# A change to a kernel

A Trainium2 kernel in raw Bass. Each change is traced through the code before it is run; then its result is given, and at the end why.

## The inputs

From the reference program:

~~~python
D_MODEL = 1024
BATCH = 1
SEQ = 512
DEPTH = 1
DEC_BATCH = 1
DEC_SEQ = 32
PAST_LEN = 1024
CHUNK = 64
N_META = 16
CONV_CH = 512
CONV_WIDTH = 31
SB_HEADS = 8
SB_HEAD_DIM = 64
SB_WIDTH = SB_HEADS * SB_HEAD_DIM
MIX_WIDTH = CONV_CH + SB_WIDTH
IN_WIDTH = 2 * CONV_CH + 3 * SB_WIDTH
Q_BLOCK = 128
N_GROUPS = 4
EXPERTS_PER_GROUP = 8
N_EXPERTS = N_GROUPS * EXPERTS_PER_GROUP
TOP_K = 2
D_EXPERT = 256
EPS = 1e-6
kernel_name = 'hymba_conformer_stickbreak_hmoe_stream'
_drawn_inputs = setup_inputs
def setup_inputs(seed: int = 0) -> dict:
    key = jax.random.key(seed)
    ks = jax.random.split(key, 24)
    f32 = jnp.float32
    nrm = lambda k, shape, s: jax.random.normal(k, shape, f32) * s
    return {
        'x_prompt': nrm(ks[0], (BATCH, SEQ, D_MODEL), 1.0),
        'x_sample': nrm(ks[1], (DEC_BATCH, DEC_SEQ, D_MODEL), 1.0),
        'cache_k': nrm(ks[2], (DEPTH, DEC_BATCH, PAST_LEN, SB_HEADS, SB_HEAD_DIM), 1.0),
        'cache_v': nrm(ks[3], (DEPTH, DEC_BATCH, PAST_LEN, SB_HEADS, SB_HEAD_DIM), 1.0),
        'cache_conv': nrm(ks[4], (DEPTH, DEC_BATCH, CONV_WIDTH - 1, CONV_CH), 0.5),
        'meta_tokens': nrm(ks[5], (N_META, D_MODEL), 1.0),
        'g_mix': 1.0 + nrm(ks[6], (DEPTH, D_MODEL), 0.02),
        'w_in': nrm(ks[7], (DEPTH, D_MODEL, IN_WIDTH), D_MODEL ** -0.5),
        'conv_w': nrm(ks[8], (DEPTH, CONV_WIDTH, CONV_CH), CONV_WIDTH ** -0.5),
        'conv_b': nrm(ks[9], (DEPTH, CONV_CH), 0.02),
        'conv_ln_g': 1.0 + nrm(ks[10], (DEPTH, CONV_CH), 0.02),
        'conv_ln_b': nrm(ks[11], (DEPTH, CONV_CH), 0.02),
        'g_sb': 1.0 + nrm(ks[12], (DEPTH, SB_WIDTH), 0.02),
        'w_out': nrm(ks[13], (DEPTH, MIX_WIDTH, D_MODEL), MIX_WIDTH ** -0.5),
        'g_ffn': 1.0 + nrm(ks[14], (DEPTH, D_MODEL), 0.02),
        'w_router_group': nrm(ks[15], (DEPTH, D_MODEL, N_GROUPS), D_MODEL ** -0.5),
        'b_router_group': nrm(ks[16], (DEPTH, N_GROUPS), 0.01),
        'w_router_expert': nrm(ks[17], (DEPTH, D_MODEL, N_EXPERTS), D_MODEL ** -0.5),
        'b_router_expert': nrm(ks[18], (DEPTH, N_EXPERTS), 0.01),
        'w_expert_in': nrm(ks[19], (DEPTH, N_EXPERTS, D_MODEL, 2 * D_EXPERT), D_MODEL ** -0.5),
        'w_expert_out': nrm(ks[20], (DEPTH, N_EXPERTS, D_EXPERT, D_MODEL), D_EXPERT ** -0.5),
        'g_final': 1.0 + nrm(ks[21], (D_MODEL,), 0.02),
    }
def setup_inputs(seed=0):
    import zlib
    import numpy as np
    out = dict(_drawn_inputs(seed))
    spreads = {}
    factors = {'conv_ln_b': 3.663,
     'g_ffn': 2.726,
     'b_router_group': 8.0,
     'b_router_expert': 4.091,
     'g_final': 2.749}
    for name, (base, spread) in spreads.items():
        noise = np.random.default_rng([zlib.crc32(name.encode()), seed]).standard_normal(out[name].shape)
        drawn = base * np.exp(spread * noise) if base else spread * noise
        out[name] = __import__('jax').numpy.asarray(drawn.astype(out[name].dtype))
    for name, factor in factors.items():
        out[name] = (out[name] * factor).astype(out[name].dtype)
    return out
~~~

## The kernel

This version passes the check below. Parts that the changes do not touch are left out, as marked.

~~~python
from contextlib import ExitStack
import concourse.bass as bass
from concourse import mybir
ALU = mybir.AluOpType
ACT = mybir.ActivationFunctionType
AX = mybir.AxisListType
F32 = mybir.dt.float32
F32R = mybir.dt.float32r
BF16 = mybir.dt.bfloat16
I32 = mybir.dt.int32
U32 = mybir.dt.uint32
P = 128
D = 1024
KD = D // P
CC = 512
NI = CC // P
HEADS, HD = 8, 64
META, SEQ, TS, PAST = 16, 512, 32, 1024
TP = META + SEQ
S0 = TP + 16
COLS = S0 + TS
HALF = COLS // 2
ROWS = [P, P, P, P, COLS - 4 * P]
NC = len(ROWS)
TAPS = 31
HIST = TAPS - 1
UW = HIST + TP + HIST + TS
US = HIST + TP
EPS = 1e-6
NEG = -1.0e30
ZCLAMP = 30.0
NG, EPG, NE, FE = 4, 8, 32, 256
TILE = 64
NTILE = COLS // TILE
BIGF = 65536.0
PAIRS = NE // 2
RING = 3
TAPS_EARLY = (13, 13, 13, 50)
TAPS_STEP = 2
LN_STEP = 24
LAG = 5
POOL_ADDS = (0,)
POOL_NORMS = (0, 1)
WSLOTS = 6
WARM = 12
HSLOTS = 3
MORE_TURNED, MORE_XT, MORE_GU, MORE_SIL, MORE_ACT, MORE_ACT_TURNED, MORE_ACT_T, MORE_ROWS, MORE_SCALED = range(1, 10)
MORE = MORE_SCALED
def build(nc, x_prompt, x_sample, cache_k, cache_v, cache_conv, meta, g_mix, w_in, conv_w, conv_b,
          ln_g, ln_b, g_sb, w_out, g_ffn, w_rg, b_rg, w_re, b_re, w_ei, w_eo, g_fin,
          y_p, y_s, nk_p, nv_p, ncv_p, nk_s, nv_s, ncv_s):
    with ExitStack() as ctx:
        def sb(name, shape, dt=F32):
            return ctx.enter_context(nc.sbuf_tensor(name, shape, dt))
        def sem(name):
            return ctx.enter_context(nc.semaphore(name))
        ps = ctx.enter_context(nc.psum_tensor("ps", [P, 8, 512], F32))
        x = sb("x", [P, NC, D])
        def sb_rounded(name, cols):
            with nc.sbuf_tensor(name, [P, cols], F32R) as t:
                return t
        low_r = sb_rounded("low_r", 4608)
        low = sb("low", [P, 14256])
        cw_r = sb_rounded("cw_r", 4608 + 1024 * HSLOTS)
        cw = sb("cw", [P, 8192])
        big_r = sb_rounded("big_r", 1024 * WSLOTS)
        big = sb("big", [P, 4 * 6144])
        lowf = low[:, :]
        ht = lowf[:, 0:4608].rearrange("p (k t) -> p k t", k=KD)
        qk = lowf[:, 4608:9216].rearrange("p (k t) -> p k t", k=KD)
        vflat = lowf[:, 9216:11776]
        v = vflat.rearrange("p (c n) -> p c n", c=NC)
        uflat = lowf[:, 11776:14256]
# ... lines 74 to 83 left out
        cwt = sb("cwt", [P, NI, TAPS])
        stat = sb("stat", [P, 48])
        stat_o = sb("stat_o", [P, NC * HEADS])
        nhalf = sb("nhalf", [P, 1])
# ... lines 88 to 95 left out
        def part(lo, n):
            return big[:, lo:lo + n]
        win = [part(s * 1024, 1024).rearrange("p (k n) -> p k n", k=KD) for s in range(WSLOTS)]
        wv = part(6144, 4096).rearrange("p (k n) -> p k n", k=KD)
# ... lines 100 to 125 left out
        osq = part(10752, NC * CC).rearrange("p (c n) -> p c n", c=NC)
        h2 = [vflat[:, 0:1024], uflat[:, 0:1024]]
        gff = uflat[:, 1024:2048]
        sq2 = vflat[:, 1024:2048]
        wrt = vflat[:, 2048:2048 + KD * (NG + NE)].rearrange("p (k n) -> p k n", k=KD)
# ... lines 131 to 139 left out
        GU_BANK = (2, 3, 7)
# ... lines 141 to 146 left out
        def late(lo, n):
            return cw[:, 3072 + lo:3072 + lo + n]
        def early(lo, n):
            return rest[:, 1672 + lo:1672 + lo + n]
# ... lines 151 to 185 left out
        h2_dram = nc.dram_tensor("h2_dram", (COLS, D), F32, kind="Internal").ap()
        tab_dram = nc.dram_tensor("tab_dram", (COLS * NE, 4), F32, kind="Internal").ap()
        y_dram = nc.dram_tensor("y_dram", (2 * COLS, D), F32, kind="Internal").ap()
# ... lines 189 to 202 left out
        dve_chain = sem("dve_chain")
        var_ready = sem("var_ready")
        rstd_ready = sem("rstd_ready")
# ... lines 206 to 252 left out
        res_done = sem("res_done")
        x2_ready = sem("x2_ready")
        ssq2_ready = sem("ssq2_ready")
        h2_ready = sem("h2_ready")
        h2_turned = sem("h2_turned")
        h2t_ready = sem("h2t_ready")
        logit_done = sem("logit_done")
        h2_stored = [sem(f"h2_stored{b}") for b in range(2)]
# ... lines 261 to 311 left out
        ROOTS_BEFORE = NC + 2 + NC
        N_CONST = 16
        EARLY_CONST = 9
# ... lines 315 to 334 left out
        NS = len(steps)
# ... lines 336 to 344 left out
        def pair_loop(eng, step, tail=0):
            for g in range(RING):
                step(g, g, 0)
            rounds = (PAIRS - tail) // RING
            with eng.Fori(1, rounds) as n:
                for s in range(RING):
                    step(n * RING + s, s, n)
            for g in range(rounds * RING, PAIRS):
                step(g, g % RING, g // RING)
        def peeled(g):
            return isinstance(g, int)
        def by_partition(t, k):
            return t.rearrange("p (q k) -> p k q", k=k)
        def each_further_tile(eng, tile, before=lambda: None):
            eng.wait_ge(ent_ready, 1)
            most = eng.value_load(cnt[0:1, NE:NE + 1], min_val=0, max_val=COLS)
# ... lines 361 to 372 left out
        def _(sp):
# ... lines 374 to 381 left out
            def load_x(c):
                lo = P * c - META
                sp.dma_start(x[:, c, :], xp[lo:lo + P]).then_inc(x_loaded[c], 16)
# ... lines 385 to 434 left out
            sp.dma_start(wrt[:, :, NG:], w_re[0].rearrange("(p k) n -> p k n", p=P)).then_inc(router_loaded, 16)
            sp.dma_start(gff, g_ffn[0:1].broadcast_to([P, D])).then_inc(router_loaded, 16)
            sp.dma_start(bias36[:, 0:NG], b_rg[0:1].broadcast_to([P, NG])).then_inc(router_loaded, 16)
            sp.dma_start(bias36[:, NG:], b_re[0:1].broadcast_to([P, NE])).then_inc(router_loaded, 16)
            def load_wi(g, s, half):
                q = 2 * s + half
                if not peeled(g) or g >= RING:
                    sp.wait_ge(gu_done, g - RING + 1)
                e = bass.ds(g * 2 + half, 1)
                sp.dma_start(wi[q], w_ei[0, e].rearrange("a (p k) n -> p (a k) n", p=P)).then_inc(wi_loaded[q], 16)
            def load_wo(g, s):
                if not peeled(g) or g >= RING:
                    sp.wait_ge(y_done, g - RING + 1)
                for half in range(2):
                    q = 2 * s + half
                    e = bass.ds(g * 2 + half, 1)
                    sp.dma_start(wo[q], w_eo[0, e].rearrange("a (p k) n -> p (a k) n", p=P)).then_inc(wo_loaded[q], 16)
            load_wi(0, 0, 0)
            load_wi(0, 0, 1)
            for c in range(NC):
                if c == 4:
                    sp.wait_ge(res_done, NC)
                    load_wi(2, 2, 0)
                sp.wait_ge(h2_ready, c + 1)
                sp.dma_start(h2_dram[P * c:P * c + ROWS[c], :], h2[c % 2][0:ROWS[c], :]).then_inc(h2_stored[c % 2], 16)
                if c == 0:
                    load_wo(0, 0)
# ... lines 462 to 465 left out
            sp.wait_ge(logit_done, NC)
            sp.wait_ge(h2_stored[0], 16 * 3)
            sp.wait_ge(gathered[0], 16)
            load_wi(2, 2, 1)
            sp.wait_ge(h2_stored[1], 16 * 2)
            sp.wait_ge(tab_ready, 2)
            load_wo(2, 2)
            def step(g, s):
                load_wi(g, s, 0)
                load_wi(g, s, 1)
                load_wo(g, s)
# ... lines 477 to 485 left out
            def more(n, e, t):
                sp.wait_ge(more_free, n + 1)
                sp.dma_start(more_tab, tab_dram[bass.ds(t * (TILE * NE), TILE * NE), :].rearrange(
                    "(s m) f -> s m f", m=NE)[:, bass.ds((e % 2) * PAIRS + e // 2, 1), :].rearrange(
                    "s m f -> s (m f)")).then_inc(more_loaded, 16)
                sp.dma_start(wi[0], w_ei[0, bass.ds(e, 1)].rearrange("a (p k) n -> p (a k) n", p=P)).then_inc(more_loaded, 16)
                sp.dma_start(wo[0], w_eo[0, bass.ds(e, 1)].rearrange("a (p k) n -> p (a k) n", p=P)).then_inc(more_loaded, 16)
# ... lines 493 to 502 left out
            for c in range(NC):
                if c in POOL_NORMS:
                    sp.wait_ge(yo2_ready, POOL_NORMS.index(c) + 1)
                else:
                    sp.wait_ge(yo_ready, c + 1 - sum(q < c for q in POOL_NORMS))
                if c == 0:
                    sp.dma_start(y_p[0, 0:P - META], yo[c][META:P, :]).then_inc(yo_stored, 16)
# ... lines 510 to 516 left out
        def _(pool):
            done = [0]
            def const(ins):
                done[0] += 1
                ins.then_inc(const_ready, 1)
            def settled():
                pool.wait_ge(const_ready, done[0])
# ... lines 524 to 535 left out
            def keep(t, op, mult, fill=0.0):
                const(pool.affine_select(out=t, in_=t, pattern=[[-mult, P]], compare_op=op, fill=fill,
                                         base=0, channel_multiplier=mult))
# ... lines 539 to 545 left out
            def root(t):
                roots[0] += 1
                pool.wait_ge(var_ready, roots[0])
                pool.tensor_tensor(t, t, nhalf[0:t.shape[0], :].broadcast_to(list(t.shape)), ALU.pow).then_inc(rstd_ready, 1)
            for c in range(NC):
                root(stat[0:ROWS[c], 24 + c:25 + c])
# ... lines 552 to 554 left out
            def lower(j):
                slot = win[j % WSLOTS]
                pool.wait_ge(w_hi_ready, j + 1)
                pool.tensor_tensor(w_lo[j % WSLOTS], slot, w_hi[j % HSLOTS].bitcast(F32), ALU.subtract).then_inc(w_lo_ready, 1)
# ... lines 559 to 613 left out
            pool.wait_ge(res_done, 1)
            def iota(out, pattern, base=0, by_partition=0):
                pool.iota(out, pattern, base=base, channel_multiplier=by_partition,
                          allow_small_or_imprecise_dtypes=True).then_inc(zero_ready, 1)
# ... lines 618 to 632 left out
            pool.wait_ge(tab_ready, 1)
            pool.wait_ge(h2_stored[0], 16 * 3)
            pool.wait_ge(h2_stored[1], 16 * 2)
            pool.wait_ge(zero_ready, EARLY_CONST + 3)
            def gather(g, s):
                if not peeled(g) or g >= RING:
                    pool.wait_ge(xg_turned, g - RING + 1)
                pool.tensor_copy(idx[s], tab[:, bass.ds(g, 1), 0:1].rearrange("p a f -> p (a f)")).then_inc(idx_ready, 1)
                pool.wait_ge(idx_ready, g + 1)
                pool.sem_inc(pool_passed, 1)
                pool.indirect_dma_start(
                    out=xg[s], out_offset=None, in_=h2_dram,
                    in_offset=bass.IndirectOffsetOnAxis(ap=idx[s].bitcast(U32), axis=0),
                    bounds_check=COLS - 1, oob_is_err=False).then_inc(gathered[s], 16)
            def gates(g, s):
                if not peeled(g) or g >= RING:
                    pool.wait_ge(yg_ready, g - RING + 1)
                if peeled(g) and g == 0:
                    pool.wait_ge(tab_ready, 2)
                pool.tensor_copy(gat[s], tab[:, bass.ds(g, 1), 2:3].rearrange("p a f -> p (a f)")).then_inc(gat_ready, 1)
            def scatter(g, s, n):
                if not peeled(g) or g >= RING:
                    pool.wait_ge(scattered[s], n * 16)
                pool.tensor_copy(oidx[s], tab[:, bass.ds(g, 1), 1:2].rearrange("p a f -> p (a f)")).then_inc(oidx_ready, 1)
                pool.wait_ge(oidx_ready, g + 1)
                pool.wait_ge(yg_ready, g + 1)
                pool.sem_inc(pool_passed, 1)
                pool.indirect_dma_start(
                    out=y_dram, out_offset=bass.IndirectOffsetOnAxis(ap=oidx[s].bitcast(U32), axis=0),
                    in_=yg[s], in_offset=None, bounds_check=2 * COLS - 1,
                    oob_is_err=False).then_inc(scattered[s], 16)
            def step(g, s, n):
                gather(g, s)
                gates(g - LAG + RING, (s - LAG) % RING)
                scatter(g - LAG, (s - LAG) % RING, n - 2 if s < LAG - RING else n - 1)
# ... lines 668 to 686 left out
            def more(n, e, t):
# ... lines 688 to 704 left out
                pool.sem_inc(more_free, 1)
            def table():
                pool.memset(fill, BIGF).then_inc(pool_chain, 1)
                pool.wait_ge(pool_chain, 3)
                pool.dma_start(tab_dram.rearrange("(p r) f -> p (r f)", p=P), fill).then_inc(tab_filled, 16)
                pool.wait_ge(tab_filled, 16)
                for k in range(2):
                    for c in range(NC):
                        w = ROWS[c]
                        pool.indirect_dma_start(
                            out=tab_dram, out_offset=bass.IndirectOffsetOnAxis(ap=adr[k][0:w, c:c + 1].bitcast(U32), axis=0),
                            in_=ent[k][0:w, c, :], in_offset=None, bounds_check=COLS * NE - 1,
                            oob_is_err=False).then_inc(tab_stored, 16)
                pool.wait_ge(tab_stored, 16 * 2 * NC)
                pool.sem_inc(more_free, 1)
            each_further_tile(pool, more, table)
            pool.sem_inc(experts_done, 1)
            def scale_out(c):
                pool.wait_ge(scaled, POOL_NORMS.index(c) + 1)
                pool.wait_ge(gfn_loaded, 16)
                pool.tensor_tensor(yo[c], yo[c], gfn, ALU.mult).then_inc(yo2_ready, 1)
# ... lines 726 to 736 left out
        def _(pe):
# ... lines 738 to 740 left out
            def turn_input(c):
                w = ROWS[c]
                pe.wait_ge(h_ready, c + 1)
                if c >= 2:
                    pe.wait_ge(ht_ready, c - 1)
                pt = ps[:, 2 * (c % 2):2 * (c % 2) + 2, :].rearrange("p b (k t) -> p (b k) t", t=P)
                for k in range(KD):
                    mm = pe.transpose(pt[:, k, 0:w], h1[c % 2][0:w, P * k:P * k + P], ident[0:w, 0:w])
                mm.then_inc(h_turned, 1)
# ... lines 750 to 879 left out
            def mean():
                pe.wait_ge(o_ready, max(ended[0], ended[1]))
                pe.wait_ge(ln_summed, NI - 1)
                for half in range(2):
                    mm = pe.matmul(ps[:, 6 + half, 0:HALF], nones[:, :], lnt[:, HALF * half:HALF * half + HALF],
                                   start=True, stop=True)
                mm.then_inc(mean_done, 1)
            def variance():
                pe.wait_ge(ln_summed, 2 * (NI - 1))
                for half in range(2):
                    mm = pe.matmul(ps[:, 6 + half, 0:HALF], nones[:, :], lnr[:, HALF * half:HALF * half + HALF],
                                   start=True, stop=True)
                mm.then_inc(var_done, 1)
# ... lines 893 to 922 left out
            pe.wait_ge(o_ready, 2 + HEADS)
            def project(c, ks, ns=range(2)):
                w = ROWS[c]
                if w < P:
                    for k in ks:
                        for n in ns:
                            mm = pe.matmul(ps[w * n:w * n + w, 4 + n, :], mixt[:, k, P * c:P * c + w],
                                           wout[:, k, 512 * n:512 * n + 512], start=k == 0, stop=k == KD - 1,
                                           skip_group_check=True)
                    mm.then_inc(res_done, 1)
                    return
                for n in ns:
                    for k in ks:
                        mm = pe.matmul(ps[0:w, 4 + 2 * (c % 2) + n, :], mixt[:, k, P * c:P * c + w],
                                       wout[:, k, 512 * n:512 * n + 512], start=k == 0, stop=k == KD - 1,
                                       skip_group_check=True)
                if ks.stop == KD and ns.stop == 2:
                    mm.then_inc(res_done, 1)
            project(0, range(NI))
# ... lines 942 to 952 left out
            def turn_h2(c):
                w = ROWS[c]
                pe.wait_ge(h2_ready, c + 1)
                if c >= 1:
                    pe.wait_ge(h2t_ready, c)
                else:
                    pe.wait_ge(co_ready, 2)
                pt = ps[:, 0:2, :].rearrange("p b (k t) -> p (b k) t", t=P)
                for k in range(KD):
                    mm = pe.transpose(pt[:, k, 0:w], h2[c % 2][0:w, P * k:P * k + P], ident[0:w, 0:w])
                mm.then_inc(h2_turned, 1)
            def logits(c):
                if c == 0:
                    pe.wait_ge(router_loaded, 16 * 5)
                    pe.wait_ge(mixb_ready, NC)
                if c >= 2:
                    pe.wait_ge(at_ready, c - 1)
                w = ROWS[c]
                pe.wait_ge(h2t_ready, c + 1)
                for k in range(KD):
                    mm = pe.matmul(ps[0:w, 2 + c % 2, 0:36], h2t[:, k, P * c:P * c + w], wrt[:, k, :],
                                   start=k == 0, stop=k == KD - 1, skip_group_check=True)
                mm.then_inc(logit_done, 1)
            def positions(c):
                w = ROWS[c]
                pe.wait_ge(picks_ready, c + 1)
                for a in range(c + 1):
                    r = ROWS[a]
                    mm = pe.matmul(ps[0:w, 2 + c % 2, 64:64 + NE], (tril if a == c else onesb)[0:r, 0:w],
                                   mb[0:r, NE * a:NE * a + NE], start=a == 0, stop=a == c, skip_group_check=True)
                mm.then_inc(pos_done, 1)
            def totals():
                pe.wait_ge(x2_ready, NC + 1)
                for c in range(NC):
                    w = ROWS[c]
                    mm = pe.matmul(ps[:, 5, 0:NE], onesb[0:w, :], mb[0:w, NE * c:NE * c + NE],
                                   start=c == 0, stop=c == NC - 1, skip_group_check=True)
                mm.then_inc(pos_done, 1)
            def table(c):
                w = ROWS[c]
                pe.wait_ge(places_ready, c + 1)
                pe.wait_ge(entries_ready, c + 1)
                if c == 0:
                    pe.wait_ge(x2_ready, 4)
                for half in range(2):
                    for k in range(2):
                        mm = pe.matmul(ps[TILE * half:TILE * half + TILE, 6, 0:2 * PAIRS], place[c][0:w, k, :],
                                       entry[c][0:w, k].rearrange("p f (g h) -> p h f g", h=2)[:, half],
                                       start=k == 0 and c == 0, stop=k == 1 and c == NC - 1, skip_group_check=True)
                if c == NC - 1:
                    mm.then_inc(tab_summed, 1)
            def gate_table():
                pe.wait_ge(gentry_ready, NC)
                for c in range(NC):
                    w = ROWS[c]
                    for half in range(2):
                        for k in range(2):
                            mm = pe.matmul(ps[TILE * half:TILE * half + TILE, 7, 0:PAIRS], place[c][0:w, k, :],
                                           gentry[c][0:w, k].rearrange("p (g h) -> p h g", h=2)[:, half],
                                           start=k == 0 and c == 0, stop=k == 1 and c == NC - 1, skip_group_check=True)
                mm.then_inc(gates_summed, 1)
            def busy(n):
                for _ in range(n):
                    pe.matmul(ps[:, 7, 0:P], ident[:, :], ident[:, :], start=True, stop=True)
            project(0, range(NI, KD))
            project(1, range(NI, KD))
            turn_h2(0)
            pe.wait_ge(x2_ready, 1)
            project(2, range(KD), range(1))
            logits(0)
            turn_h2(1)
            project(2, range(KD), range(1, 2))
            logits(1)
            pe.wait_ge(x2_ready, 2)
            project(3, range(KD), range(1))
            turn_h2(2)
            positions(0)
            project(3, range(KD), range(1, 2))
            positions(1)
            logits(2)
            pe.wait_ge(x2_ready, 3)
            project(4, range(KD))
            turn_h2(3)
            positions(2)
            logits(3)
            turn_h2(4)
            positions(3)
            logits(4)
            pe.wait_ge(x2_ready, 4)
            for c in range(3):
                table(c)
            busy(4)
            positions(4)
            totals()
            table(3)
            table(4)
            busy(WARM)
            gate_table()
            def turn(g, s, n):
                pe.wait_ge(gathered[s], n * 16 + 16)
                if not peeled(g) or g >= 1:
                    pe.wait_ge(xt_ready, g)
                for k in range(KD):
                    mm = pe.transpose(ps[:, k // 4, P * (k % 4):P * (k % 4) + P], xg[s][:, P * k:P * k + P], ident[:, :])
                mm.then_inc(xg_turned, 1)
            def gate_up(g, s, n):
                for half in range(2):
                    pe.wait_ge(wi_loaded[2 * s + half], n * 16 + 16)
                pe.wait_ge(xt_ready, g + 1)
                if peeled(g) and g == 2:
                    pe.wait_ge(tab_ready, 2)
                if not peeled(g) or g >= RING:
                    pe.wait_ge(act_ready, g - RING + 1)
                for k in range(KD):
                    for half in range(2):
                        mm = pe.matmul(ps[TILE * half:TILE * half + TILE, GU_BANK[s], :],
                                       xt[s][:, k, TILE * half:TILE * half + TILE], wi[2 * s + half][:, k, :],
                                       start=k == 0, stop=k == KD - 1, skip_group_check=True)
                mm.then_inc(gu_done, 1)
            def turn_act(g):
                pe.wait_ge(act_ready, g + 1)
                if not peeled(g) or g >= 1:
                    pe.wait_ge(act_t_ready, g)
                for k in range(2):
                    mm = pe.transpose(ps[:, 6, P * k:P * k + P], gact[:, P * k:P * k + P], ident[:, :])
                mm.then_inc(act_turned, 1)
# ... lines 1079 to 1094 left out
            def step(g, s, n):
                gate_up(g, s, n)
                if not (peeled(g) and g == PAIRS - 1):
                    turn(g + 1, (s + 1) % RING, n if s + 1 < RING else n + 1)
                turn_act(g)
                down(g, s, n)
# ... lines 1101 to 1130 left out
        def _(act):
            def square_sum(out, src, acc):
                return act.activation(out, src, ACT.Square, accum_out=acc)
            def sumsq_input(c):
                w = ROWS[c]
                act.wait_ge(x_loaded[c], 32 if c in (0, 4) else 16)
                if c >= 1:
                    act.wait_ge(ssq_ready, c)
                square_sum(sq1[0:w, :], x[0:w, c, :], stat[0:w, c:c + 1]).then_inc(ssq_ready, 1)
            def copy_v(c):
                w = ROWS[c]
                act.wait_ge(v_done, c + 1)
                if w == P:
                    act.copy(v[0:w, c, :], ps[0:w, 4 + c % 2, :]).then_inc(v_ready, 1)
                    return
                for n in range(2):
                    act.copy(v[0:w, c, CC // 2 * n:CC // 2 * n + CC // 2], ps[w * n:w * n + w, 4 + n, 0:CC // 2]).then_inc(v_ready, 1)
# ... lines 1148 to 1157 left out
            def upper(j):
                act.wait_ge(win_loaded[j % WSLOTS], 16 * (j // WSLOTS + 1))
                if j >= HSLOTS:
                    act.wait_ge(proj_done, j - HSLOTS + 1)
                act.copy(w_hi[j % HSLOTS], win[j % WSLOTS]).then_inc(w_hi_ready, 1)
# ... lines 1163 to 1187 left out
            def weights(s):
                st = steps[s]
                (r0, r1), n = st["rows"], st["n"]
                act.wait_ge(zr_ready, s + 1)
                if s >= 3:
                    act.wait_ge(av_done, s - 2)
                act.activation(wt[s % 3][r0:r1, 0:n], ps[r0:r1, s % 4, 0:n], ACT.Exp).then_inc(w_ready, 1)
# ... lines 1195 to 1228 left out
            def copy_h2t(c):
                w = ROWS[c]
                act.wait_ge(h2_turned, c + 1)
                act.copy(h2t[:, :, P * c:P * c + w],
                         ps[:, 0:2, :].rearrange("p b (k t) -> p (b k) t", t=P)[:, :, 0:w]).then_inc(h2t_ready, 1)
            def sumsq_x2(c):
                w = ROWS[c]
                act.wait_ge(x2_ready, c + 1)
                if c >= 1:
                    act.wait_ge(ssq2_ready, c)
                if w == P:
                    square_sum(sq2[0:w, :], x[0:w, c, :], stat[0:w, 8 + c:9 + c]).then_inc(ssq2_ready, 1)
                    return
                square_sum(sq2[0:w, 0:512], x[0:w, c, 0:512], stat[0:w, 8 + c:9 + c]).then_inc(ssq2_ready, 1)
                act.wait_ge(x2_ready, NC + 1)
                square_sum(sq2[0:w, 512:1024], x[0:w, c, 512:1024], stat[0:w, 45:46]).then_inc(ssq2_ready, 1)
            act.preload_act_table_set("natural_log_exp_and_others")
            sumsq_x2(0)
# ... lines 1247 to 1259 left out
            def silu(g, s):
                act.wait_ge(gu_done, g + 1)
                if not peeled(g) or g >= 1:
                    act.wait_ge(act_turned, g)
                act.activation(gact.rearrange("p (k q) -> p k q", k=2), by_partition(ps[:, GU_BANK[s], 0:FE], 2),
                               ACT.Silu).then_inc(sil_ready, 1)
            def gated_rows(g, s, n):
                act.wait_ge(y_done, g + 1)
                act.wait_ge(gat_ready, g + 1)
                if not peeled(g) or g >= RING:
                    act.wait_ge(scattered[s], n * 16)
                act.activation(yg[s].rearrange("p (m n) -> p m n", m=2), ps[:, 4:6, :],
                               ACT.Copy, scale=gat[s]).then_inc(yg_ready, 1)
            def step(g, s, n):
                silu(g, s)
                gated_rows(g, s, n)
            pair_loop(act, step, tail=1)
            def more(n, e, t):
                act.wait_ge(more_chain, n * MORE + MORE_GU)
                act.activation(gact[0:TILE, :].rearrange("p (k q) -> p k q", k=2), by_partition(ps[0:TILE, 2, 0:FE], 2),
                               ACT.Silu).then_inc(more_chain, 1)
                act.wait_ge(more_chain, n * MORE + MORE_ROWS)
                act.activation(yg[0][0:TILE].rearrange("p (m n) -> p m n", m=2), ps[0:TILE, 4:6, :], ACT.Copy,
                               scale=more_tab[:, 2:3]).then_inc(more_chain, 1)
            each_further_tile(act, more)
            for c in range(NC):
                w = ROWS[c]
                act.wait_ge(sum_ready, c + 1)
                if c >= 1:
                    act.wait_ge(ssq3_ready, c)
                square_sum(sq3[0:w, :], x[0:w, c, :], stat[0:w, 16 + c:17 + c]).then_inc(ssq3_ready, 1)
                if c - 1 in POOL_NORMS:
                    act.wait_ge(rstd_ready, ROOTS_BEFORE + c)
                    act.activation(yo[c - 1], x[:, c - 1, :], ACT.Copy, scale=stat[:, 39 + c:40 + c]).then_inc(scaled, 1)
        @block.vector
        def _(dve):
            chain = [0]
            rooted = [0]
            def halves(t):
                return t.rearrange("p (a t) -> p a t", a=2)
            def link(ins):
                chain[0] += 1
                ins.then_inc(dve_chain, 1)
                dve.wait_ge(dve_chain, chain[0])
            def rstd(dst, src, scale):
                dve.tensor_scalar(dst, src, scale, EPS, ALU.mult, ALU.add).then_inc(var_ready, 1)
                rooted[0] += 1
                dve.wait_ge(rstd_ready, rooted[0])
            def scale_input(c):
                w = ROWS[c]
                dve.wait_ge(ssq_ready, c + 1)
                rstd(stat[0:w, 24 + c:25 + c], stat[0:w, c:c + 1], 1.0 / D)
                if c >= 2:
                    dve.wait_ge(h_turned, c - 1)
                dve.tensor_scalar(h1[c % 2][0:w, :], x[0:w, c, :], stat[0:w, 24 + c:25 + c], None,
                                  ALU.mult).then_inc(h_ready, 1)
            def copy_ht(c):
                w = ROWS[c]
                dve.wait_ge(h_turned, c + 1)
                pt = ps[:, 2 * (c % 2):2 * (c % 2) + 2, :].rearrange("p b (k t) -> p (b k) t", t=P)
                dve.tensor_tensor(ht[:, :, P * c:P * c + w], pt[:, :, 0:w],
                                  vt[:, 0:KD].unsqueeze(2).broadcast_to([P, KD, w]), ALU.mult).then_inc(ht_ready, 1)
# ... lines 1322 to 1337 left out
            def tap(i, j):
                if j == 0:
                    link(dve.tensor_scalar(conv[:, i, :], u[:, i, 0:CW], cwt[:, i, 0:1], None, ALU.mult))
                else:
                    link(dve.scalar_tensor_tensor(conv[:, i, :], u[:, i, j:j + CW], cwt[:, i, j:j + 1],
                                                  conv[:, i, :], ALU.mult, ALU.add))
                if j == TAPS - 1:
                    for dst, src in ((yc[:, i, 0:TP], conv[:, i, 0:TP]), (yc[:, i, S0:COLS], conv[:, i, US:US + TS])):
                        dve.tensor_scalar(dst, src, vt[:, 8 + i:9 + i], None, ALU.add).then_inc(yc_ready, 1)
            CW = UW - HIST
            taps = [(i, j) for i in range(NI) for j in range(TAPS)]
# ... lines 1349 to 1359 left out
            def deviation(i):
                if i == 0:
                    dve.wait_ge(mean_done, 1)
                    dve.wait_ge(yc_ready, 2 * NI)
                dve.scalar_tensor_tensor(halves(yc[:, i, :]), ps[:, 6:8, 0:HALF], 1.0 / CC,
                                         halves(yc[:, i, :]), ALU.mult, ALU.add).then_inc(dev_ready, 1)
            def variances():
                dve.wait_ge(var_done, 1)
                dve.tensor_scalar(halves(lnv), ps[:, 6:8, 0:HALF], -1.0 / CC, EPS, ALU.mult, ALU.add).then_inc(lnv_ready, 1)
            def refine(j):
                if j == 0:
                    dve.wait_ge(lnr_done, 1)
                    dve.wait_ge(lnv_ready, 1)
                    link(dve.tensor_tensor(lnt, lnr, lnr, ALU.mult))
                elif j == 1:
                    link(dve.tensor_tensor(lnt, lnt, lnv, ALU.mult))
                elif j == 2:
                    link(dve.tensor_scalar(lnt, lnt, -0.5, 1.5, ALU.mult, ALU.add))
                else:
                    link(dve.tensor_tensor(lnr, lnr, lnt, ALU.mult))
                    dve.wait_ge(dev_ready, NI)
            def normed(i):
                dve.tensor_tensor(yc[:, i, :], yc[:, i, :], lnr, ALU.mult).then_inc(norm_ready, 1)
            def clamp(s):
                st = steps[s]
                (r0, r1), n = st["rows"], st["n"]
                dve.wait_ge(z_ready, s + 1)
                if s >= 3:
                    dve.wait_ge(el_ready, s - 2)
                dve.tensor_scalar(za[s % 3][r0:r1, 0:n], ps[r0:r1, s % 4, 0:n], ZCLAMP, None, ALU.min).then_inc(zc_ready, 1)
            def softplus(s):
                st = steps[s]
                (r0, r1), n = st["rows"], st["n"]
                dve.wait_ge(l_done, s + 1)
                if s >= 3:
                    dve.wait_ge(zr_ready, s - 2)
                    dve.wait_ge(cs_ready, sums[s - 3])
                dve.tensor_tensor(el[s % 3][r0:r1, 0:n], ps[r0:r1, s % 4, 0:n], za[s % 3][r0:r1, 0:n],
                                  ALU.max).then_inc(el_ready, 1)
            def unit_out(s):
                st = steps[s]
                if not st["last"]:
                    return
                dve.wait_ge(av_done, s + 1)
                o = ps[:, unit_bank(st["unit"]), :]
# ... lines 1405 to 1430 left out
            q = 0
            for lo, w, cc in ((0, P, slice(0, 4)), (0, 64, slice(4, 5))):
                k = cc.stop - cc.start
                link(dve.tensor_tensor(osq[0:w, cc, :], ot[0:w, cc, :], ot[0:w, cc, :], ALU.mult))
                st8 = stat_o[0:w, q:q + k * HEADS]
                link(dve.tensor_reduce(st8, osq[0:w, cc, :].rearrange("p c (h d) -> p (c h) d", d=HD), AX.X, ALU.add))
                rstd(st8, st8, 1.0 / HD)
                o4 = ot[0:w, cc, :].rearrange("p c (h d) -> p (c h) d", d=HD)
                ins = dve.tensor_tensor(o4, o4, st8.unsqueeze(2).broadcast_to([w, k * HEADS, HD]), ALU.mult)
                q += k * HEADS
                if q < NC * HEADS:
                    link(ins)
                else:
                    ins.then_inc(onorm_ready, 1)
            for c in range(NC):
                w = ROWS[c]
                dve.wait_ge(o_turned, c + 1)
                dve.tensor_tensor(mixt[:, NI:2 * NI, P * c:P * c + w],
                                  ps[:, 2 + c % 2, :].rearrange("p (i t) -> p i t", i=NI)[:, :, 0:w],
                                  vt[:, 20:24].unsqueeze(2).broadcast_to([P, NI, w]), ALU.mult).then_inc(mixb_ready, 1)
            def wide(t, n):
                return t.unsqueeze(2).broadcast_to([P, NC, n])
            def c3(t):
                return t.rearrange("p (c n) -> p c n", c=NC)
            def residual(c):
                w = ROWS[c]
                dve.wait_ge(res_done, c + 1)
                if w == P:
                    dve.tensor_tensor(x[0:w, c, :].rearrange("p (a n) -> p a n", a=2), x[0:w, c, :].rearrange("p (a n) -> p a n", a=2),
                                      ps[0:w, 4 + 2 * (c % 2):6 + 2 * (c % 2), :], ALU.add).then_inc(x2_ready, 1)
                else:
                    for n in range(2):
                        cols = slice(512 * n, 512 * n + 512)
                        dve.tensor_tensor(x[0:w, c, cols], x[0:w, c, cols], ps[w * n:w * n + w, 4 + n, :], ALU.add).then_inc(x2_ready, 1)
            def normed_h2(c):
                w = ROWS[c]
                dve.wait_ge(ssq2_ready, c + 1)
                if w == P:
                    rstd(stat[0:w, 32 + c:33 + c], stat[0:w, 8 + c:9 + c], 1.0 / D)
                else:
                    link(dve.tensor_scalar(stat[0:w, 8 + c:9 + c], stat[0:w, 8 + c:9 + c], 1.0 / D, EPS, ALU.mult, ALU.add))
                    dve.wait_ge(ssq2_ready, c + 2)
                    dve.scalar_tensor_tensor(stat[0:w, 32 + c:33 + c], stat[0:w, 45:46], 1.0 / D, stat[0:w, 8 + c:9 + c],
                                             ALU.mult, ALU.add).then_inc(var_ready, 1)
                    rooted[0] += 1
                    dve.wait_ge(rstd_ready, rooted[0])
                if c >= 2:
                    dve.wait_ge(h2_turned, c - 1)
                    dve.wait_ge(h2_stored[c % 2], 16 * (c // 2))
                dve.scalar_tensor_tensor(h2[c % 2][0:w, :].rearrange("p (k q) -> p k q", k=KD), by_partition(x[0:w, c, :], KD),
                                         stat[0:w, 32 + c:33 + c], by_partition(gff[0:w, :], KD),
                                         ALU.mult, ALU.mult).then_inc(h2_ready, 1)
            def choose(c):
                w = ROWS[c]
                lgg, lge = lg[0:w, c, 0:NG], lg[0:w, c, NG:NG + NE]
                dve.wait_ge(logit_done, c + 1)
                link(dve.tensor_tensor(lg[0:w, c, :], ps[0:w, 2 + c % 2, 0:36], bias36[0:w, :], ALU.add))
                link(dve.tensor_reduce(gmax[0:w, c:c + 1], lgg, AX.X, ALU.max))
                link(dve.scalar_tensor_tensor(gscore[0:w], lgg, gmax[0:w, c:c + 1], fall4[0:w], ALU.is_equal, ALU.mult))
                link(dve.tensor_reduce(gfirst[0:w], gscore[0:w], AX.X, ALU.max))
                link(dve.tensor_scalar(gother[0:w], gscore[0:w], gfirst[0:w], 1.0, ALU.is_equal, ALU.subtract))
                le3 = lge.rearrange("p (g e) -> p g e", g=NG)
                link(dve.scalar_tensor_tensor(le3, gother[0:w].unsqueeze(2).broadcast_to([w, NG, EPG]), -NEG, le3,
                                              ALU.mult, ALU.add))
                link(dve.max(top8[0:w, c, :], lge))
                link(dve.max_index(at8[0:w, :], top8[0:w, c, :], lge))
                link(dve.tensor_scalar(picked[0:w, :], at8[0:w, 0:2], beyond[0:w, c:c + 1], None, ALU.add))
                link(dve.tensor_tensor(pick[c][0:w], io32[0:w].unsqueeze(1).broadcast_to([w, 2, NE]),
                                       picked[0:w].unsqueeze(2).broadcast_to([w, 2, NE]), ALU.is_equal))
                dve.tensor_tensor(mb[0:w, NE * c:NE * c + NE], pick[c][0:w, 0, :], pick[c][0:w, 1, :], ALU.add).then_inc(picks_ready, 1)
            def place_at(c):
                w = ROWS[c]
                dve.wait_ge(pos_done, c + 1)
                pos = ps[0:w, 2 + c % 2, 64:64 + NE]
                if c < 2:
                    for k in range(2):
                        link(dve.tensor_tensor(few32[0:w], pos, pick[c][0:w, k, :], ALU.mult))
                        ins = dve.tensor_reduce(at[0:w, c, k:k + 1], few32[0:w], AX.X, ALU.add)
                        if k == 0:
                            link(ins)
                else:
                    t = tmp[0:w, 0:2 * NE].rearrange("p (k e) -> p k e", k=2)
                    link(dve.tensor_tensor(t, pos.unsqueeze(1).broadcast_to([w, 2, NE]), pick[c][0:w], ALU.mult))
                    ins = dve.tensor_reduce(at[0:w, c, :], t, AX.X, ALU.add)
                ins.then_inc(at_ready, 1)
                dve.wait_ge(at_ready, c + 1)
            def places(c):
                w = ROWS[c]
                dve.tensor_tensor(place[c][0:w], iotile[0:w].unsqueeze(1).broadcast_to([w, 2, TILE]),
                                  at[0:w, c, :].unsqueeze(2).broadcast_to([w, 2, TILE]), ALU.is_equal).then_inc(places_ready, 1)
            def entries(c):
                w = ROWS[c]
                dve.tensor_tensor(entry[c][0:w], pick[c][0:w].unsqueeze(2).broadcast_to([w, 2, 2, NE]),
                                  low2[0:w, c].unsqueeze(3).broadcast_to([w, 2, 2, NE]), ALU.mult).then_inc(entries_ready, 1)
            dve.wait_ge(router_loaded, 16 * 5)
            residual(0)
            dve.wait_ge(zero_ready, EARLY_CONST)
            link(dve.tensor_scalar(beyond, colid, float(TP), BIGF, ALU.is_ge, ALU.mult))
            link(dve.scalar_tensor_tensor(beyond, colid, float(S0), beyond, ALU.is_lt, ALU.mult))
            link(dve.tensor_scalar(low2.rearrange("p c k f -> p c (k f)"), wide(colid, 4), -BIGF, None, ALU.add))
            link(dve.tensor_scalar(low2[:, :, 1, 1], low2[:, :, 1, 1], float(COLS), None, ALU.add))
            normed_h2(0)
            residual(1)
            normed_h2(1)
            residual(2)
            normed_h2(2)
            choose(0)
            choose(1)
            place_at(0)
            place_at(1)
            residual(3)
            normed_h2(3)
            choose(2)
            residual(4)
            place_at(2)
            for c in range(2):
                places(c)
                entries(c)
            normed_h2(4)
            places(2)
            entries(2)
            choose(3)
            choose(4)
            place_at(3)
            places(3)
            entries(3)
            entries(4)
            place_at(4)
            places(4)
            dve.tensor_tensor(c3(gex), lg[:, :, 0:NG], wide(gmax, NG), ALU.subtract).then_inc(gsub_ready, 1)
            m1, m2 = top8[:, :, 0], top8[:, :, 1]
            gsum, esum, t0, e2, pg, p1, p2 = (sm[:, 5 * k:5 * k + 5] for k in range(7))
            g12 = sm[:, 40:40 + 2 * NC].rearrange("p (c k) -> p c k", c=NC)
            dve.tensor_tensor(e2, m2, m1, ALU.subtract).then_inc(gsub_ready, 1)
            dve.tensor_tensor(c3(ex), lg[:, :, NG:NG + NE], m1.unsqueeze(2).broadcast_to([P, NC, NE]), ALU.subtract).then_inc(gsub_ready, 1)
            dve.wait_ge(tab_summed, 1)
            sums2 = ps[:, 6, 0:2 * PAIRS].rearrange("p (f g) -> p g f", f=2)
            dve.tensor_scalar(tab[:, :, 0:2], sums2, BIGF, None, ALU.add).then_inc(tab_ready, 1)
            dve.wait_ge(gexp_ready, 2)
            link(dve.tensor_reduce(gsum, c3(gex), AX.X, ALU.add))
            link(dve.reciprocal(pg, gsum))
            dve.wait_ge(eexp_ready, 1)
            link(dve.tensor_reduce(esum, c3(ex), AX.X, ALU.add))
            link(dve.reciprocal(p1, esum))
            link(dve.tensor_tensor(p2, e2, p1, ALU.mult))
            link(dve.tensor_tensor(t0, p1, p2, ALU.add))
            link(dve.reciprocal(t0, t0))
            link(dve.tensor_tensor(t0, t0, pg, ALU.mult))
            link(dve.tensor_tensor(g12[:, :, 0], p1, t0, ALU.mult))
            link(dve.tensor_tensor(g12[:, :, 1], p2, t0, ALU.mult))
            for c in range(NC):
# ... lines 1582 to 1584 left out
            def further_tiles():
                dve.wait_ge(zero_ready, EARLY_CONST + 3)
                for k in range(2):
                    link(dve.tensor_copy(ent[k][:, :, 0], colid))
                    link(dve.tensor_scalar(ent[k][:, :, 1], colid, float(COLS * k), None, ALU.add))
                    link(dve.tensor_copy(ent[k][:, :, 2], g12[:, :, k]))
                t5 = tmp.rearrange("p (c k e) -> p c k e", c=NC, k=2)
# ... lines 1592 to 1602 left out
            def gates_in():
                dve.wait_ge(gates_summed, 1)
                dve.tensor_copy(tab[:, :, 2:3], ps[:, 7, 0:PAIRS].unsqueeze(2)).then_inc(tab_ready, 1)
            def copy_xt(g, s):
                dve.wait_ge(xg_turned, g + 1)
                if not peeled(g) or g >= RING:
                    dve.wait_ge(gu_done, g - RING + 1)
                dve.tensor_copy(xt[s], ps[:, 0:2, :].rearrange("p b (k t) -> p (b k) t", t=P)).then_inc(xt_ready, 1)
            def gate_times_up(g, s):
                dve.wait_ge(sil_ready, g + 1)
                ga = gact.rearrange("p (k q) -> p k q", k=2)
                dve.tensor_tensor(ga, ga, by_partition(ps[:, GU_BANK[s], FE:2 * FE], 2), ALU.mult).then_inc(act_ready, 1)
            def copy_act_t(g):
                dve.wait_ge(act_turned, g + 1)
                if not peeled(g) or g >= 1:
                    dve.wait_ge(y_done, g)
                dve.tensor_copy(gact_t, ps[:, 6, 0:2 * P].rearrange("p (k t) -> p k t", k=2)).then_inc(act_t_ready, 1)
            def step(g, s, n):
                gate_times_up(g, s)
                copy_act_t(g)
                if not (peeled(g) and g == PAIRS - 1):
                    copy_xt(g + 1, (s + 1) % RING)
# ... lines 1625 to 1628 left out
            def more(n, e, t):
                dve.wait_ge(more_chain, n * MORE + MORE_TURNED)
                dve.tensor_copy(xt[0][:, :, 0:TILE], ps[:, 0:2, :].rearrange("p b (k t) -> p (b k) t", t=P)[:, :, 0:TILE]).then_inc(more_chain, 1)
                dve.wait_ge(more_chain, n * MORE + MORE_SIL)
                ga = gact[0:TILE, :].rearrange("p (k q) -> p k q", k=2)
                dve.tensor_tensor(ga, ga, by_partition(ps[0:TILE, 2, FE:2 * FE], 2), ALU.mult).then_inc(more_chain, 1)
                dve.wait_ge(more_chain, n * MORE + MORE_ACT_TURNED)
                dve.tensor_copy(gact_t[:, :, 0:TILE], ps[:, 6, 0:2 * P].rearrange("p (k t) -> p k t", k=2)[:, :, 0:TILE]).then_inc(more_chain, 1)
            each_further_tile(dve, more)
            def add_experts(c):
                w = ROWS[c]
                if c in POOL_ADDS:
                    dve.wait_ge(y01_ready, POOL_ADDS.index(c) + 1)
                else:
                    dve.wait_ge(y_loaded[c], 32 if c < 4 else 64)
                    link(dve.tensor_tensor(y0[c][0:w, :], y0[c][0:w, :], y1[c][0:w, :], ALU.add))
                dve.tensor_tensor(x[0:w, c, :], x[0:w, c, :], y0[c][0:w, :], ALU.add).then_inc(sum_ready, 1)
            def mean_square(c):
                w = ROWS[c]
                dve.wait_ge(ssq3_ready, c + 1)
                dve.tensor_scalar(stat[0:w, 40 + c:41 + c], stat[0:w, 16 + c:17 + c], 1.0 / D, EPS, ALU.mult, ALU.add).then_inc(var_ready, 1)
                rooted[0] += 1
            def norm_out(c):
                w = ROWS[c]
                if c in POOL_NORMS:
                    return
                dve.wait_ge(rstd_ready, before + c + 1)
                dve.scalar_tensor_tensor(yo[c][0:w, :], x[0:w, c, :], stat[0:w, 40 + c:41 + c], gfn[0:w, :],
                                         ALU.mult, ALU.mult).then_inc(yo_ready, 1)
# ... lines 1658 to 1667 left out
_INS = ['x_prompt', 'x_sample', 'cache_k', 'cache_v', 'cache_conv', 'meta_tokens', 'g_mix', 'w_in',
        'conv_w', 'conv_b', 'conv_ln_g', 'conv_ln_b', 'g_sb', 'w_out', 'g_ffn', 'w_router_group',
        'b_router_group', 'w_router_expert', 'b_router_expert', 'w_expert_in', 'w_expert_out', 'g_final']
_OUTS = [(1, SEQ, D), (1, TS, D), (1, 1, TP, HEADS, HD), (1, 1, TP, HEADS, HD), (1, 1, HIST, CC),
         (1, 1, TS, HEADS, HD), (1, 1, TS, HEADS, HD), (1, 1, HIST, CC)]
def kernel(**inputs):
# ... lines 1674 to 1679 left out
    for name in _INS:
        a = _np.ascontiguousarray(inputs[name])
        arrays[f"in_{name}"] = a
        args.append(nc.dram_tensor(f"in_{name}", a.shape, _mybir.dt.from_np(a.dtype), kind="ExternalInput").ap())
    for i, shape in enumerate(_OUTS):
        args.append(nc.dram_tensor(f"out_{i}", shape, _mybir.dt.float32, kind="ExternalOutput").ap())
# ... lines 1686 to 1689 left out
~~~

## The check

Each version is built for the chip and then run in the instruction-level simulator with its race detector on. The run must end, and the outputs must be finite and agree with the reference within bounds. A version can fail by a data race, a semaphore race, a deadlock, NaN or inf, wrong values, a read of memory that it has not written, or a refusal by the build. The simulator fills memory that was never written with NaN and refuses most reads of bytes that still belong to an earlier tile. The race detector takes semaphore waits and drains, with what follows from them, as order. Queue order serves between TensorE's matmuls and transposes, except in the row-tile case below; on another engine it does not order a compute instruction's write after an earlier compute instruction's read, whatever the distance. It also counts as data races, when nothing orders them, two engines on one PSUM bank and 32-partition quadrant, reads included; two matmuls from different row tiles of one tiling mode into one bank and quadrant; and two Pool instructions in which different Q7 cores both read or both write the same 16 partitions, the cores being counted from each operand's start partition. A wait on an engine's compute instruction covers its earlier compute instructions. Most reads of SBUF or PSUM bytes last written under another tensor's name are refused, padding included.

## Change 1, to the kernel above

~~~diff
--- before.py
+++ after.py
@@ -39,8 +39,8 @@
 TAPS_STEP = 2
 LN_STEP = 24
 LAG = 5
-POOL_ADDS = (0,)
-POOL_NORMS = (0, 1)
+POOL_ADDS = ()
+POOL_NORMS = ()
 WSLOTS = 6
 WARM = 12
 HSLOTS = 3
@@ -1034,14 +1034,15 @@
             project(4, range(KD))
             turn_h2(3)
             positions(2)
+            pe.wait_ge(x2_ready, 4)
+            busy(6)
             logits(3)
             turn_h2(4)
+            logits(4)
+            for c in range(2):
+                table(c)
             positions(3)
-            logits(4)
-            pe.wait_ge(x2_ready, 4)
-            for c in range(3):
-                table(c)
-            busy(4)
+            table(2)
             positions(4)
             totals()
             table(3)
@@ -1464,22 +1465,26 @@
                         dve.tensor_tensor(x[0:w, c, cols], x[0:w, c, cols], ps[w * n:w * n + w, 4 + n, :], ALU.add).then_inc(x2_ready, 1)
             def normed_h2(c):
                 w = ROWS[c]
+                h = h2[c % 2][0:w, :]
+                if c >= 2:
+                    dve.wait_ge(h2_turned, c - 1)
+                    dve.wait_ge(h2_stored[c % 2], 16 * (c // 2))
+                def times_gain(ks):
+                    return dve.tensor_tensor(h.rearrange("p (k q) -> p k q", k=KD)[:, ks], by_partition(x[0:w, c, :], KD)[:, ks],
+                                             by_partition(gff[0:w, :], KD)[:, ks], ALU.mult)
+                link(times_gain(slice(0, KD // 2)))
                 dve.wait_ge(ssq2_ready, c + 1)
                 if w == P:
-                    rstd(stat[0:w, 32 + c:33 + c], stat[0:w, 8 + c:9 + c], 1.0 / D)
+                    dve.tensor_scalar(stat[0:w, 32 + c:33 + c], stat[0:w, 8 + c:9 + c], 1.0 / D, EPS, ALU.mult, ALU.add).then_inc(var_ready, 1)
                 else:
                     link(dve.tensor_scalar(stat[0:w, 8 + c:9 + c], stat[0:w, 8 + c:9 + c], 1.0 / D, EPS, ALU.mult, ALU.add))
                     dve.wait_ge(ssq2_ready, c + 2)
                     dve.scalar_tensor_tensor(stat[0:w, 32 + c:33 + c], stat[0:w, 45:46], 1.0 / D, stat[0:w, 8 + c:9 + c],
                                              ALU.mult, ALU.add).then_inc(var_ready, 1)
-                    rooted[0] += 1
-                    dve.wait_ge(rstd_ready, rooted[0])
-                if c >= 2:
-                    dve.wait_ge(h2_turned, c - 1)
-                    dve.wait_ge(h2_stored[c % 2], 16 * (c // 2))
-                dve.scalar_tensor_tensor(h2[c % 2][0:w, :].rearrange("p (k q) -> p k q", k=KD), by_partition(x[0:w, c, :], KD),
-                                         stat[0:w, 32 + c:33 + c], by_partition(gff[0:w, :], KD),
-                                         ALU.mult, ALU.mult).then_inc(h2_ready, 1)
+                link(times_gain(slice(KD // 2, KD)))
+                rooted[0] += 1
+                dve.wait_ge(rstd_ready, rooted[0])
+                dve.tensor_scalar(h, h, stat[0:w, 32 + c:33 + c], None, ALU.mult).then_inc(h2_ready, 1)
             def choose(c):
                 w = ROWS[c]
                 lgg, lge = lg[0:w, c, 0:NG], lg[0:w, c, NG:NG + NE]
@@ -1537,18 +1542,16 @@
             choose(0)
             choose(1)
             place_at(0)
+            residual(3)
             place_at(1)
-            residual(3)
             normed_h2(3)
             choose(2)
             residual(4)
+            normed_h2(4)
             place_at(2)
-            for c in range(2):
+            for c in range(3):
                 places(c)
                 entries(c)
-            normed_h2(4)
-            places(2)
-            entries(2)
             choose(3)
             choose(4)
             place_at(3)
~~~

### Trace

1. The diff, in its order.
   - Hunk 1: `POOL_ADDS` and `POOL_NORMS` become empty. This touches Pool's adds and norms, Act's scaled copy, the SP output waits, and DVE's `add_experts` and `norm_out`.
   - Hunk 2: in the PE queue, `pe.wait_ge(x2_ready, 4)` moves up and is followed by `busy(6)` (bank 7). `logits(4)`, `table(0)` and `table(1)` now come before `positions(3)`, and `table(2)` after it. Banks 2, 3, 6 and 7 are touched.
   - Hunk 3: `normed_h2` is split. Half of x times gain is computed into h2 before the `ssq2_ready` wait, the other half after the variance, then h2 is scaled in place. It touches `x`, `gff`, `h2`, `stat`, `dve_chain`, `var_ready` and `rstd_ready`.
   - Hunk 4: in the DVE queue, `residual(3)` moves before `place_at(1)`, `normed_h2(4)` goes straight after `residual(4)`, and `places`/`entries` for 0 to 2 follow `place_at(2)`.

2. Hunk 1. Does an empty tuple leave a wait short?
   - SP: `sp.wait_ge(yo_ready, c + 1 - sum(q < c for q in POOL_NORMS))` becomes `c + 1`. `norm_out` no longer returns early, so it makes five increments.
   - `add_experts` takes the else branch for c = 0: it waits `y_loaded[0]` at 32, links y0 + y1, then adds into x.
   - Act's `c - 1 in POOL_NORMS` is never true, so `scaled` is unused.
   - The loops that call `scale_out` and the tail of DVE lie in omitted lines. The DVE wait for `gfn` is not printed, although chunks 2 to 4 already went through that path. No fault is printed here.

3. Hunk 2, bank 7. `busy(6)` writes `ps[:, 7, 0:P]`. `project(3)` uses banks 6 and 7 (4 + 2·1 + n), and `residual(3)` reads them and raises `x2_ready` to 4. The moved `pe.wait_ge(x2_ready, 4)` stands directly before `busy(6)`, so the read is over before the write.

4. Hunk 2, banks 2 and 3. `logits(3)` writes bank 3 after `at_ready` 2, which is `place_at(1)`, the last reader of `positions(1)`. `logits(4)` writes bank 2 after `at_ready` 3, which is `place_at(2)`. `positions(3)` waits `picks_ready` 4, so `choose(3)` has finished reading bank 3; `positions(4)` waits 5 and does the same for bank 2. `table(0)` starts bank 6 after `x2_ready` 4. Only its c = 0 matmuls have `start` true, and no other matmul in the moved block writes bank 6, so its accumulation stays intact.

5. Deadlock, run by hand with both new queues.
   - DVE: `place_at(0)` needs `pos_done` 1. PE reaches `positions(0)` after `turn_h2(2)`, which needs `h2_ready` 3 and `picks_ready` 1; both come earlier on DVE.
   - `residual(3)` needs `res_done` 4, which is the second half of `project(3)`, behind `positions(0)` only. `place_at(1)` needs `positions(1)`, with `picks_ready` 2 already there.
   - `choose(2)` needs `logits(2)`, with `at_ready` 1 there. `residual(4)` needs `project(4)`, with `x2_ready` 3 there.
   - `normed_h2(4)` needs `h2_turned` 3 (`turn_h2(2)`), `h2_stored[0]` at 32 (stores 0 and 2), and `ssq2_ready` 5 then 6. Act's order between these lies partly in omitted lines.
   - `place_at(2)` needs `positions(2)`, with `picks_ready` 3 there. `choose(3)` and `choose(4)` need `logits(3)` and `logits(4)`, whose `at_ready` 2 and 3 precede them.
   - `table(0)` and `table(1)` need `places_ready` 2, issued before `choose(3)`; `positions(3)` needs `picks_ready` 4. The printed waits contain no cycle.

6. Hunk 3, new operands. `gff` is filled by an SP DMA counted in `router_loaded`. DVE waits `router_loaded` at 80 before `residual(0)`, so those bytes are there. Both inputs and the output are F32 SBUF from partition 0, so no two quadrants differ. The `[:, ks]` slice takes k 0 to 3 or 4 to 7 of the rearranged view, and together they fill all 1024 columns.

7. Hunk 3, overwriting h2. For c >= 2 the two waits `h2_turned` c − 1 and `h2_stored[c % 2]` now precede the first write: at c = 2 these are 1 and 16, at c = 4 they are 3 and 32. That covers `turn_h2(c-2)` and its store. For c = 0 and 1 the bytes belong to `vflat` and `uflat`. `residual(0)` waits `res_done` 1, which covers PE's earlier reads of v; the stores of v lie in omitted lines.

8. Hunk 3, the read of x. Who orders the write of x[:, c] before the first `times_gain`?
   - Before the change, the first reader of x in `normed_h2` stood behind `dve.wait_ge(ssq2_ready, c + 1)`. Act raises that after `act.wait_ge(x2_ready, c + 1)`, so it also ordered DVE behind its own `residual(c)`.
   - Now `link(times_gain(slice(0, KD // 2)))` stands ahead of that wait. `link` waits after its instruction, not before it.
   - c = 0: `residual(0)` is followed by four `link` calls (`beyond` twice, `low2` twice). A wait on an engine's compute instruction covers its earlier compute instructions, so x[:, 0] is settled.
   - c = 1: `residual(1)` ends in `.then_inc(x2_ready, 1)`, with no DVE wait on it. `normed_h2(1)` comes next, and `if c >= 2` is false. The next DVE instruction is `times_gain`, reading `by_partition(x[0:w, 1, :], KD)[:, 0:4]`. These bytes were written by the instruction directly in front, with no semaphore wait between.
   - The Trainium skill says in its VectorE page that the pipeline DRAIN does not make a same-engine read after write safe: without a semaphore the tail of the previous op's output is read stale. Queue order therefore gives no order here.

9. Do the other chunks meet it too?
   - c = 2: between `residual(2)` and `times_gain` stand `h2_turned` 1 and `h2_stored[0]` 16. Both trace back to `h2_ready` 1, which precedes `residual(2)`, so neither covers it.
   - c = 3: `place_at(1)` lies between, and its `link` calls and `at_ready` wait cover `residual(3)`.
   - c = 4: `residual(4)` runs directly before `normed_h2(4)`, whose waits `h2_turned` 3 and `h2_stored[0]` 32 stem from earlier instructions. Its second write (columns 512 to 1023) is immediately in front of the read.
   - Chunks 1, 2 and 4 are therefore unordered.

10. Rest of hunk 3. The in-place scaling comes after the second `link`, which covers both halves and the variance write, and after `rstd_ready`. `rooted` still rises once per call, so the `var_ready` and `rstd_ready` counts hold.

11. Weighing. The wait cycle, PSUM banks, counts and operands close on the printed lines. The unordered read of x[:, 1] behind `residual(1)` exists on every schedule, because both instructions sit back to back in one queue with no wait. It is met first at c = 1. The expected outcome is a data-race report on `x` between two DVE instructions.

Verdict before the run: it fails with a data race (chance of passing: 5 in 100).

### Result

The version failed with a data race.

~~~text
RaceCondition: Single-core race (core 0)
READ(x) without proper synchronization with prior op WRITE(x) which is DVE instruction #307, but this READ is only synchronized with DVE instructions through #305.
Prior Instruction I-4892 : DVE TensorTensor wait:S[res_done]>=2 out=[dt.float32@x_set+1024:[[5120, 128], [1, 1024]]] in=[dt.float32@x_set+1024:[[5120, 128], [1, 1024]], dt.float32@ps_set+3072:[[4096, 128], [1, 1024]]] op=AluOpType.add  update:S[x2_ready]++1
Current Instruction I-4893 : DVE TensorTensor out=[dt.float32@low_set+11776:[[14256, 128], [1, 512]]] in=[dt.float32@x_set+1024:[[5120, 128], [1, 4], [8, 128]], dt.float32@low_set+12800:[[14256, 128], [1, 4], [8, 128]]] op=AluOpType.mult  update:S[dve_chain]++1
~~~

## Trying a fix

Steps 8 and 9 found it. Prior #307 (`res_done` at 2, `x_set+1024`) is `residual(1)`; current I-4893 is the first `times_gain` of `normed_h2(1)`, covered only through #305. A wait on `x2_ready`, 6 for chunk 4, supplies the order for every chunk.

~~~diff
--- before.py
+++ after.py
@@ -1473,4 +1473,5 @@
                     return dve.tensor_tensor(h.rearrange("p (k q) -> p k q", k=KD)[:, ks], by_partition(x[0:w, c, :], KD)[:, ks],
                                              by_partition(gff[0:w, :], KD)[:, ks], ALU.mult)
+                dve.wait_ge(x2_ready, c + 1 if w == P else NC + 1)
                 link(times_gain(slice(0, KD // 2)))
                 dve.wait_ge(ssq2_ready, c + 1)
~~~

`residual(c)` always precedes `normed_h2(c)` and brings `x2_ready` to c + 1, or to 6 after the two writes of chunk 4, so the wait is met by DVE's own earlier work and adds no cycle. Chunks 1, 2 and 4 are closed alike. The remaining risk is a fault hidden behind the first: the omitted `gfn` wait and the storage of `yo[0]` and `yo[1]` under empty `POOL_NORMS`, or earlier users of the `h2` bytes. Chance of passing: 82 in 100.

The patched version passed the check.

The run confirms that `dve.wait_ge(x2_ready, c + 1 if w == P else NC + 1)` removes the race and that the check finds no other fault behind it; the patched version was not run on a chip. The patch cures the fault: both halves of `times_gain` keep their places, and only the overlap of `residual(c)` with the first read is given up. The forecast's doubts about the `gfn` wait and the storage of `yo[0]` and `yo[1]` were guesses at left-out lines. No hunk was tested alone.

## Why change 1 failed

The rule comes from the check, where queue order off TensorE is not order, and from the VectorE page that step 8 cites, which reports stale tails measured on trn2. Before the change, `dve.wait_ge(ssq2_ready, c + 1)` protected the read through Act's own wait on `x2_ready`; for the second write of chunk 4 the wait at `c + 2` did so. Whether this strided read would be stale on a chip was not run.

The trace in hindsight. Step 8 decided it, by finding the lost order and clearing c = 0 through the `link` waits. Step 9 holds as well: `by_partition` makes k the fast index of x, so at c = 4 the read of k 0 to 3 steps by 8 across all 1024 columns and meets both writes of `residual(4)`. The run reported chunk 1 only; chunks 2 and 4 rest on the code. The patched version settles the doubts on deadlock, PSUM banks and empty tuples for the simulator; steps 2, 5 and 7 rested partly on left-out lines.

To carry over. When a read on any engine but TensorE is hoisted above a semaphore wait, check whether that wait was also what ordered the engine behind its own preceding write, directly or through another engine; a wait placed after the read does not replace it.
